# A change to a kernel

A Trainium2 kernel in Tile. Each change is traced through the code before it is run; then its result is given, and at the end why.

## The inputs

From the reference program:

~~~python
D_MODEL = 1024
BATCH = 1
SEQ = 1024
DEPTH = 2
DEC_BATCH = 8
DEC_SEQ = 8
PAST_LEN = 2048
PAGE_SIZE = 128
HEAD_DIM = 64
N_HEADS = 8
N_KV_HEADS = 2
GQA_GROUP = N_HEADS // N_KV_HEADS
D_ATTN = N_HEADS * HEAD_DIM
D_KV = N_KV_HEADS * HEAD_DIM
WINDOW = 128
BLOCK = 128
D_CONV = D_MODEL // 2
CONV_WIDTH = 31
POOL_WINDOWS = (2, 4, 8, 16)
N_POOL_GROUPS = len(POOL_WINDOWS)
POOL_GROUP_DIM = D_MODEL // N_POOL_GROUPS
POOL_BUF = max(POOL_WINDOWS) - 1
D_FF = -(-(8 * D_MODEL) // (3 * 256)) * 256
N_EVEN = (DEPTH + 1) // 2
N_ODD = DEPTH // 2
D_IN_EVEN = 2 * D_CONV + D_ATTN + 2 * D_KV
RMS_EPS = 1e-6
LN_EPS = 1e-5
NEG_INF = -1e30
kernel_name = 'hybrid_conv_swa_pool_decoder_step'
_drawn_inputs = setup_inputs
def setup_inputs(seed: int = 0) -> dict:
    key = jax.random.key(seed)
    ks = jax.random.split(key, 24)
    f32 = jnp.float32
    def nrm(k, shape, scale):
        return jax.random.normal(k, shape, f32) * scale
    win_buf = min(WINDOW, PAST_LEN)
    return {
        'x_prompt': nrm(ks[0], (BATCH, SEQ, D_MODEL), 1.0),
        'x_sample': nrm(ks[1], (DEC_BATCH, DEC_SEQ, D_MODEL), 1.0),
        'cache_conv': nrm(ks[2], (N_EVEN, DEC_BATCH, CONV_WIDTH - 1, D_CONV), 0.5),
        'cache_k': nrm(ks[3], (N_EVEN, DEC_BATCH, win_buf, N_KV_HEADS, HEAD_DIM), 1.0),
        'cache_v': nrm(ks[4], (N_EVEN, DEC_BATCH, win_buf, N_KV_HEADS, HEAD_DIM), 1.0),
        'state_pool': nrm(ks[5], (N_ODD, DEC_BATCH, POOL_BUF, D_MODEL), 1.0),
        'norm_mix': 1.0 + nrm(ks[6], (DEPTH, D_MODEL), 0.02),
        'norm_ffn': 1.0 + nrm(ks[7], (DEPTH, D_MODEL), 0.02),
        'w_in': nrm(ks[8], (N_EVEN, D_MODEL, D_IN_EVEN), D_MODEL ** -0.5),
        'q_norm': 1.0 + nrm(ks[9], (N_EVEN, HEAD_DIM), 0.02),
        'k_norm': 1.0 + nrm(ks[10], (N_EVEN, HEAD_DIM), 0.02),
        'sinks': nrm(ks[11], (N_EVEN, N_HEADS), 0.5),
        'w_dw': nrm(ks[12], (N_EVEN, CONV_WIDTH, D_CONV), CONV_WIDTH ** -0.5),
        'b_dw': nrm(ks[13], (N_EVEN, D_CONV), 0.02),
        'conv_norm_g': 1.0 + nrm(ks[14], (N_EVEN, D_CONV), 0.02),
        'conv_norm_b': nrm(ks[15], (N_EVEN, D_CONV), 0.02),
        'w_out': nrm(ks[16], (N_EVEN, D_CONV + D_ATTN, D_MODEL), (D_CONV + D_ATTN) ** -0.5),
        'w_pool': nrm(ks[17], (N_ODD, N_POOL_GROUPS, POOL_GROUP_DIM, POOL_GROUP_DIM), POOL_GROUP_DIM ** -0.5),
        'pool_scale': 1.0 + nrm(ks[18], (N_ODD, D_MODEL), 0.02),
        'w_gate': nrm(ks[19], (DEPTH, D_MODEL, D_FF), D_MODEL ** -0.5),
        'w_up': nrm(ks[20], (DEPTH, D_MODEL, D_FF), D_MODEL ** -0.5),
        'w_down': nrm(ks[21], (DEPTH, D_FF, D_MODEL), D_FF ** -0.5),
    }
def setup_inputs(seed=0):
    import zlib
    import numpy as np
    out = dict(_drawn_inputs(seed))
    spreads = {}
    factors = {'norm_ffn': 3.126,
     'q_norm': 25.55,
     'sinks': 165.458,
     'b_dw': 3.269,
     'conv_norm_g': 5.577,
     'conv_norm_b': 6.514,
     'pool_scale': 73.244}
    for name, (base, spread) in spreads.items():
        noise = np.random.default_rng([zlib.crc32(name.encode()), seed]).standard_normal(out[name].shape)
        drawn = base * np.exp(spread * noise) if base else spread * noise
        out[name] = __import__('jax').numpy.asarray(drawn.astype(out[name].dtype))
    for name, factor in factors.items():
        out[name] = (out[name] * factor).astype(out[name].dtype)
    return out
~~~

## The kernel

This version passes the check below. Parts that the changes do not touch are left out, as marked.

~~~python
from collections import deque
from contextlib import ExitStack
import numpy as np
import concourse.bass as bass
import concourse.tile as tile
from concourse import mybir
from concourse.masks import make_identity
F32 = mybir.dt.float32
F32R = mybir.dt.float32r
BF16 = mybir.dt.bfloat16
AF = mybir.ActivationFunctionType
ALU = mybir.AluOpType
AX = mybir.AxisListType
PSUM = bass.MemoryType.PSUM
P = 128
D = 1024
KT = D // P
SEQ = 1024
DEC = 8
NS = DEC * DEC
FF = 2816
FT = FF // P
CW = 31
HALO = CW - 1
CT = 4
HD = 64
NH = 8
WIN = 128
PB = 15
RMS_EPS = 1e-6
LN_EPS = 1e-5
NEG = -1e30
TW = 272
NC = 4
C0 = (0, 272, 544, 816)
PC = (272, 272, 272, 208)
HALF = (slice(0, 64), slice(64, 128))
IN_FIRST = ['a0', 'g0', 'k', 'a1', 'g1', 'v', 'q0', 'q1', 'q2', 'q3']
IN_FILL = ['a2', 'g2', 'a3', 'g3']
PRE = (False, False, True, True)
NT = 7
LAG = 4000.0
LEAD = 4
NP = FT // 2
PROD = ('B11', 'B21', 'T2', 'T1', 'T3', 'B22', 'T4')
PRM = {}
def _prm_layout():
    at = 0
    for name, n in (('norm_mix', 2 * KT), ('norm_ffn', 2 * KT), ('pool_scale', KT), ('w_dw', CT * CW), ('b_dw', CT),
                    ('cn_g', CT), ('cn_b', CT), ('qg', 1), ('kg', 1), ('sinks', NH), ('sink_rows', 1), ('rcnt', 4 * 16)):
        PRM[name] = at
        at += n
    return at
NPRM = _prm_layout()
def _units():
    u = [('in', n) for n in IN_FIRST + IN_FILL]
    u += [('out', k) for k in range(KT)]
    return u
UNITS = _units()
FFN = {}
# ... lines 61 to 64 left out
POOLW = len(UNITS) + len(FFN)
OUTW = POOLW + 2
def r32(ap):
    return ap.bitcast(F32)
class Paced:
    def __init__(self, engine, rate, fixed):
        self.engine, self.rate, self.fixed, self.t = engine, rate, fixed, 0.0
# ... lines 72 to 87 left out
class Weights:
    def __init__(self, nc, w_ap, raw_pool):
        self.nc, self.w, self.raw_pool = nc, w_ap, raw_pool
        self.slots = deque()
        self.loaded, self.next, self.ahead = deque(), 0, 1
        self.ready, self.todo, self.raws = deque(), deque(), {}
    def add_pool(self, pool, n, name):
        self.slots.extendleft((pool, f"{name}{i}") for i in range(n))
    def raw(self, i):
        t = self.raw_pool.tile([P, 1024], F32, tag="raw", name="raw")
        self.nc.sync.dma_start(out=t, in_=self.w[i])
        return t
    def slot(self):
        pool, nm = self.slots[0]
        self.slots.rotate(-1)
        hi = pool.tile([P, 1024], F32R, tag=nm + "h", name="whi")
        lo = pool.tile([P, 1024], F32R, tag=nm + "l", name="wlo")
        return hi, lo
    def load(self, convert=True):
        if self.next >= len(UNITS):
            return
# ... lines 109 to 114 left out
        def conv():
            self.S.activation(hi, raw, AF.Copy, scale=scale)
            if scale == 1.0:
                self.V.tensor_tensor(lo, raw, r32(hi), ALU.subtract)
            else:
                self.V.scalar_tensor_tensor(lo, raw, scale, r32(hi), ALU.mult, ALU.subtract)
# ... lines 121 to 123 left out
    def take(self, n):
        while len(self.loaded) < n + self.ahead and self.next < len(UNITS):
            self.load()
        return [self.loaded.popleft() for _ in range(n)]
    def split(self, src, n=1024):
        hi, lo = self.slot()
        self.S.activation(hi[:, :n], src[:, :n], AF.Copy)
        self.V.tensor_tensor(lo[:, :n], src[:, :n], r32(hi[:, :n]), ALU.subtract)
        self.ready.append((hi, lo))
    def gate_up(self, l, j):
        r = {}
        def get(n):
            if n not in r:
                r[n] = self.raw(FFN[l, j, n])
            return r[n]
        def sums():
            for n in ('A21', 'A22'):
                get(n)
            r['S1'] = self.sums.tile([P, 1024], F32, tag="S1", name="S1")
            self.V.tensor_tensor(r['S1'], r['A21'], r['A22'], ALU.add)
            self.V.tensor_tensor(r['A21'], r['A11'], r['A21'], ALU.subtract)
            self.V.tensor_tensor(r['A11'], r['S1'], r['A11'], ALU.subtract)
            self.split(r['A11'])
        def s4():
            self.V.tensor_tensor(r['A12'], r['A12'], r['A11'], ALU.subtract)
            self.split(r['A12'])
        return [lambda: self.split(get('A11')), lambda: self.split(get('A12')), sums, lambda: self.split(r['S1']),
                lambda: self.split(r['A21']), s4, lambda: self.split(r['A22'])]
    def down(self, l, j):
        return [lambda: self.split(self.raw(FFN[l, j, 'D0'])), lambda: self.split(self.raw(FFN[l, j, 'D1']))]
    def pool(self, g):
        def f():
            t = self.raw_pool.tile([P, 1024], F32, tag="raw", name="raw")
            self.nc.sync.dma_start(out=t[:, :512], in_=self.w[POOLW + g // 2][:, g % 2 * 512:g % 2 * 512 + 512])
            self.split(t, 512)
        return [f]
    def out(self, o):
        return [lambda: self.split(self.raw(OUTW + o))]
    def advance(self):
        while self.todo and len(self.ready) < LEAD:
            self.todo.popleft()()
    def get(self):
        if not self.ready:
            self.todo.popleft()()
        u = self.ready.popleft()
        self.advance()
        return u
def slot(pool, i, k, dtype=F32R):
    return pool.tile([P, k, 4 * TW // k], dtype, tag=f"x{i}", name=f"x{i}")
class Act:
    def __init__(self, pool, base):
        self.pool, self.base, self.t = pool, base, {}
    def pair(self, p):
        if p not in self.t:
            self.t[p] = tuple(slot(self.pool, self.base + 2 * p + i, 2) for i in range(2))
        return self.t[p]
    def whole(self, kt):
        return tuple(t[:, kt % 2, :] for t in self.pair(kt // 2))
    def __call__(self, kt, k):
        return tuple(t[:, kt % 2, k * TW:k * TW + TW] for t in self.pair(kt // 2))
def body(tc, I, O):
    with ExitStack() as ctx:
        ctx.enter_context(tc.manual_schedule(engines={mybir.EngineType.PE}))
        _body(ctx, tc, I, O)
def _body(ctx, tc, I, O):
    nc = tc.nc
    V, S, T, G = Paced(nc.vector, 1.04, 175), Paced(nc.scalar, 0.85, 190), Paced(nc.tensor, 0, 0), nc.gpsimd
    cp = ctx.enter_context(tc.tile_pool(name="const", bufs=1))
    xp = ctx.enter_context(tc.tile_pool(name="xp", bufs=1))
    tp = ctx.enter_context(tc.tile_pool(name="tp", bufs=1))
    wraw = ctx.enter_context(tc.tile_pool(name="wraw", bufs=4))
    wa = ctx.enter_context(tc.tile_pool(name="wa", bufs=1))
    ps_pool = tc.tile_pool(name="ps", bufs=8, space=PSUM)
    ps = ps_pool.__enter__()
    W = Weights(nc, I['w'], wraw)
    W.V, W.S = V, S
    W.add_pool(wa, 3, "wa")
    prm = cp.tile([P, NPRM], F32, name="prm")
    def pcol(name, i=0, n=1):
        return prm[:, PRM[name] + i:PRM[name] + i + n]
    spare = []
    def wide():
        return tp.tile([P, PB + 2 * TW + 1], F32, tag="t", bufs=NT, name="t")
    def both():
        return pair_of(wide())
    def pair_of(t):
        return t[:, :2 * TW].rearrange("p (c t) -> p c t", c=2)
    def tmp():
        if spare:
            return spare.pop()
        t = wide()
        spare.append(t[:, TW:2 * TW])
        return t[:, :TW]
    def small(n):
        return tp.tile([P, 8], F32, tag="sm", bufs=8, name="sm")[:, :n]
    def bank():
        return ps.tile([P, 512], F32, tag="ps", name="ps")
    def bank2():
        return pp.tile([P, 2, 512], F32, tag="pp", name="pp")[:, :, :TW]
    later, bg, bg1 = [], deque(), deque()
    def flush():
        todo, later[:] = list(later), []
        for f in todo:
            f()
        pump()
    def pump(slack=0.0):
        while (bg or bg1) and V.t < T.t + slack:
            (bg or bg1).popleft()()
        V.t = max(V.t, T.t - LAG)
    def mm3(out, pairs):
        n = len(pairs)
        for i, ((wh, wl), (xh, xl)) in enumerate(pairs):
            T.matmul(out=out, lhsT=wh, rhs=xh, start=i == 0, stop=False)
            T.matmul(out=out, lhsT=wh, rhs=xl, start=False, stop=False)
            T.matmul(out=out, lhsT=wl, rhs=xh, start=False, stop=i == n - 1)
        flush()
    def wcol(u, k):
        cs = slice(k * P, (k + 1) * P)
        return u[0][:, cs], u[1][:, cs]
    def split(dst, src):
        S.activation(dst[0], src, AF.Copy)
        V.tensor_tensor(dst[1], src, r32(dst[0]), ALU.subtract)
    def split_scaled(dst, src, g):
        S.activation(dst[0], src, AF.Identity, scale=g)
        V.scalar_tensor_tensor(dst[1], src, g, r32(dst[0]), ALU.mult, ALU.subtract)
    def rsqrt_of(r, p, e, then=None):
        r0 = wide()[:, :2 * TW]
        r0 = pair_of(r0) if len(r.shape) == 3 else r0[:, :TW]
        ev = (RMS_EPS, LN_EPS)[e]
        S.activation(r0, p, AF.Abs_reciprocal_sqrt, scale=-2.0, bias=eps[:, e:e + 1])
        S.activation(r, r0, AF.Square)
        def newton():
            V.scalar_tensor_tensor(r, p, -0.5 * ev, r, ALU.add, ALU.mult)
            V.scalar_tensor_tensor(r, r, 1.5, r0, ALU.add, ALU.mult)
            if then is not None:
                then()
        later.append(newton)
    RS, SQ = {}, {}
    def new_rs(h):
        RS[h] = tp.tile([P, 2, TW], F32, tag=f"rs{h}", bufs=1, name="rs")
    def feed(src, first, k=None):
        if first and not k:
            SQ[0] = tp.tile([P, 2, TW], F32, tag="ss", bufs=1, name="ss")
        dst = SQ[0] if k is None else SQ[0][:, k]
        if first:
            S.activation(dst, src, AF.Square)
        else:
            q = both() if k is None else tmp()
            S.activation(q, src, AF.Square)
            V.tensor_tensor(dst, dst, q, ALU.add)
    big = ctx.enter_context(tc.tile_pool(name="big", bufs=1))
    def large(i):
        return big.tile([P, 4, 2 * TW], F32, tag=f"g{i}", name=f"g{i}")
    ys = big.tile([P, CT, NS], F32, name="ys")
    conv = tc.tile_pool(name="conv", bufs=1, side="right")
    cvp = conv.__enter__()
    E = [cvp.tile([P, CT, HALO + 2 * TW], F32, name="ext"), large(1)]
    X = [Act(xp, 0), Act(xp, 8)]
    kv_pool = tc.tile_pool(name="kv", bufs=1)
    kvp = kv_pool.__enter__()
    kz = kvp.tile([P, 2, SEQ + NS], F32, name="kz")
    v_tok = kvp.tile([P, 9, P], F32, name="v_tok")
    v_rest = []
    x0_pool = tc.tile_pool(name="x0", bufs=1)
    x0p = x0_pool.__enter__()
    ones_d = cp.tile([P, P], F32, name="ones_d")
    V.memset(ones_d, -0.5 / D)
    eps = cp.tile([P, 2], F32, name="eps")
    V.memset(eps[:, 0:1], RMS_EPS)
    V.memset(eps[:, 1:2], LN_EPS)
    ones_h = cp.tile([P, P], F32, name="ones_h")
# ... lines 295 to 297 left out
    ident = cp.tile([P, P], F32, name="ident")
    make_identity(nc, ident)
    ones_v = cp.tile([P, P], F32, name="ones_v")
    V.memset(ones_v, -0.5 / 512)
    V.memset(E[0][:, :, 0:HALO], 0.0)
    x0h = [x0p.tile([P, KT, 2 * TW], F32, name=f"x0{h}") for h in range(2)]
# ... lines 304 to 313 left out
    G.memset(kz[0:HD, 1, :], 0.0)
    for kt in range(KT):
        if kt in (1, 4):
            w0.pop(0)()
        split_scaled(X[0](kt, 0), x0[0][:, kt, :], pcol('norm_mix', kt))
    def measure(c):
        if c % 2 == 0:
            new_rs(c // 2)
        rs, b = RS[c // 2][:, c % 2], bank()[:, :TW]
        if c == 0:
            T.matmul(out=b, lhsT=ones_d, rhs=SQ[0][:, 0], start=True, stop=True)
        else:
            for kt in range(KT):
                q = tmp()
                S.activation(q, x0[c][:, kt, :], AF.Square)
                T.matmul(out=b, lhsT=ones_d, rhs=q, start=kt == 0, stop=kt == KT - 1)
        rsqrt_of(rs, b, 0)
        def operands():
            for kt in range(KT):
                if PRE[c]:
                    V.tensor_tensor(x0[c][:, kt, :], x0[c][:, kt, :], rs, ALU.mult)
                split_scaled(X[c // 2](kt, c % 2), x0[c][:, kt, :], pcol('norm_mix', kt))
        if c:
            later.append(operands)
    def scaled(b, c):
        if PRE[c]:
            return b
        t = tmp()
        V.tensor_tensor(t, b, RS[c // 2][:, c % 2], ALU.mult)
        return t
    V.tensor_scalar(pcol('qg'), pcol('qg'), HD ** -0.5, None, ALU.mult)
    def conv_taps(ct, h):
        e, n, a = E[h][:, ct], (2 * TW, SEQ - 2 * TW)[h], []
        def tap(k):
            wk = pcol('w_dw', ct * CW + k)
            if k == CW - 1:
                a.append((cvp, tp)[h].tile([P, 2 * TW], F32, tag=f"ca{h}", bufs=1, name="ca")[:, :n])
                V.tensor_scalar(a[0], e[:, k:k + n], wk, pcol('b_dw', ct), ALU.mult, ALU.add)
            else:
                V.scalar_tensor_tensor(a[0] if k else e[:, 0:n], e[:, k:k + n], wk, a[0], ALU.mult, ALU.add)
            if h and k == 0:
                S.activation(e[:, n:n + NS], ys[:, ct], AF.Identity, bias=pcol('b_dw', ct))
        return [lambda k=k: tap(k) for k in reversed(range(CW))]
    def conv_sample(ct, es):
        w = pcol('w_dw', ct * CW, CW)
        def part(i):
            pr = wraw.tile([P, 1024], F32, tag="raw", name="raw")[:, :32 * CW]
            pr = pr.rearrange("p (t b k) -> p t b k", t=DEC, b=4)
            for t in range(DEC):
                V.tensor_tensor(pr[:, t], es[:, 4 * i:4 * i + 4, t:t + CW],
                                w.unsqueeze(1).broadcast_to([P, 4, CW]), ALU.mult)
            V.tensor_reduce(out=ys[:, ct].rearrange("p (i b t) -> p i t b", i=2, t=DEC)[:, i], in_=pr, axis=AX.X, op=ALU.add)
        return [lambda i=i: part(i) for i in range(2)]
    class Layer:
        def __init__(self, h):
            self.h = h
            e = [E[h][:, ct, 0:2 * TW] for ct in range(CT)]
            e2 = [pair_of(x) for x in e]
            mb = bank2()
            for ct in range(CT):
                for k in range(2):
                    T.matmul(out=mb[:, k], lhsT=ones_v, rhs=e2[ct][:, k], start=ct == 0, stop=ct == CT - 1)
            def center():
                sqs = []
                for ct in range(CT):
                    V.scalar_tensor_tensor(e2[ct], mb, 2.0, e2[ct], ALU.mult, ALU.add)
                    sq = both()
                    S.activation(sq, e2[ct], AF.Square)
                    sqs.append(sq)
                later.append(lambda: var(sqs))
            def var(sqs):
                vb = bank2()
                for ct in range(CT):
                    for k in range(2):
                        T.matmul(out=vb[:, k], lhsT=ones_v, rhs=sqs[ct][:, k], start=ct == 0, stop=ct == CT - 1)
                r = pair_of((cvp, tp)[h].tile([P, 2 * TW], F32, tag=f"ca{h}", bufs=1, name="ca"))
                rsqrt_of(r, vb, 1, lambda: out(r))
            def out(r):
                for ct in range(CT):
                    V.tensor_tensor(e2[ct], e2[ct], r, ALU.mult)
                    S.activation(e[ct], e[ct], AF.Silu, scale=pcol('cn_g', ct), bias=pcol('cn_b', ct))
            later.append(center)
    def conv_split(h, y):
        for p in range(2):
            split(y.pair(2 + p), E[h][:, 2 * p:2 * p + 2, 0:2 * TW])
    def project(u, c):
        b = bank()[:, :TW]
        mm3(b, [(wcol(u, k), X[c // 2](k, c % 2)) for k in range(KT)])
        return b
    class Glu:
        def __init__(self, ct):
            self.ct = ct
            self.es = cvp.tile([P, DEC, HALO + DEC], F32, tag="exts", bufs=2, name="exts")
            G.dma_start(out=self.es[:, :, 0:HALO], in_=I['cconv'][:, ct])
            self.u = W.take(2)
        def a(self, c):
            self.b = project(self.u[0], c)
        def g(self, c):
            b, bg_ = self.b, project(self.u[1], c)
            if self.ct == 0 and c == 0:
                measure(0)
            later.append(lambda: self.out(c, b, bg_))
        def out(self, c, b, bg_):
            ct, es, h, o = self.ct, self.es, c // 2, HALO + c % 2 * TW
            th = tmp()
            S.activation(th, scaled(bg_, c), AF.Tanh, scale=0.5)
            ar = scaled(b, c)
            pump(1300.0)
            V.scalar_tensor_tensor(E[h][:, ct, o:o + PC[c]], th[:, :PC[c]], 1.0, ar[:, :PC[c]], ALU.add, ALU.mult)
            if c == 1:
                S.activation(E[1][:, ct, 0:HALO], E[0][:, ct, 2 * TW:], AF.Copy)
                bg.extend(conv_taps(ct, 0))
            if c == NC - 1:
                V.scalar_tensor_tensor(es[:, :, HALO:], th[:, 208:272].rearrange("p (b t) -> p b t", b=DEC), 1.0,
                                       ar[:, 208:272].rearrange("p (b t) -> p b t", b=DEC), ALU.add, ALU.mult)
                bg.extend(conv_sample(ct, es))
                bg1.extend(conv_taps(ct, 1))
                G.dma_start(out=O['conv_p'][:, ct], in_=E[1][:, ct, SEQ - 2 * TW:SEQ - 2 * TW + HALO])
                G.dma_start(out=O['conv_s'][:, ct], in_=es[:, :, DEC:])
    def head_norm(b, c, dsts, g):
        us, sq = scaled(b, c), tmp()
        S.activation(sq, us, AF.Square)
        def fin():
            m = bank()[:, :TW]
            T.matmul(out=m, lhsT=ones_h, rhs=sq, start=True, stop=True)
            r = tmp()
            def out():
                for rows, dst in dsts:
                    V.scalar_tensor_tensor(dst, us[rows], g[rows], r[rows], ALU.mult, ALU.mult)
            rsqrt_of(r, m, 0, out)
        later.append(fin)
    def values(b, c):
        w, n = TW, 16 * c
        vt = kvp.tile([P, 48 + TW], F32, tag="vt", bufs=2, name="vt")
# ... lines 448 to 451 left out
        else:
            V.tensor_tensor(vt[:, n:n + w], b, RS[c // 2][:, c % 2], ALU.mult)
        v_rest.append(vt[:, 2 * P:2 * P + 16 * (c + 1)])
        if c == NC - 1:
            G.dma_start(out=O['v_p'], in_=vt[:, 128:256])
            G.dma_start(out=O['v_s'], in_=vt[:, 256:320])
        def fin():
            tb = bank()
            for j in range(2):
                T.transpose(out=tb[:, j * P:(j + 1) * P], in_=vt[:, j * P:(j + 1) * P], identity=ident)
            S.activation(v_tok[:, 2 * c:2 * c + 2, :], tb[:, :2 * P].rearrange("p (j d) -> p j d", d=P), AF.Copy)
            if c == NC - 1:
                tb = bank()
                T.transpose(out=tb[0:NS, 0:P], in_=vt[:, 256:320], identity=ident)
                S.activation(v_tok[0:NS, 8, :], tb[0:NS, 0:P], AF.Copy)
        later.append(fin)
    def heads(name, u, c):
        b = project(u, c)
        o = C0[c]
        if name == 'k':
            head_norm(b, c, [(HALF[kv], kz[HALF[kv], kv, o:o + TW]) for kv in range(2)], pcol('kg'))
        elif name == 'v':
            values(b, c)
        else:
            head_norm(b, c, [(slice(0, P), Q[c // 2][:, int(name[1]), c % 2 * TW:c % 2 * TW + TW])], pcol('qg'))
    gl = Glu(0)
    u, = W.take(1)
    for c in range(NC):
        gl.a(c)
        if c == 0:
            for kt in range(KT):
                feed(x0[0][:, kt, :], kt == 0, 0)
        gl.g(c)
        if c + 1 < NC:
            measure(c + 1)
        if c == 0:
            w0.pop(0)()
        heads('k', u, c)
    flush()
    x0_pool.__exit__(None, None, None)
    att = tc.tile_pool(name="att", bufs=1)
    ap = att.__enter__()
    Q = [ap.tile([P, 4, 2 * TW], F32, name="q0"), large(0)]
    q4 = ap.tile([P, 4, P], F32, name="q4")
    bias = ap.tile([P, NH, 2 * P], BF16, name="bias")
    bias_s = ap.tile([P, 4, 192], BF16, name="bias_s")
    for i in range(2):
        bt = ap.tile([P, 4, 256], F32, tag="P", bufs=2, name="P")
        nc.sync.dma_start(out=bt, in_=I['bias'][:, 4 * i:4 * i + 4])
        S.activation(bias[:, 4 * i:4 * i + 4], bt, AF.Copy)
    bt = ap.tile([P, 4, 256], F32, tag="P", bufs=2, name="P")
    nc.sync.dma_start(out=bt[:, :, :192], in_=I['bias_s'])
    S.activation(bias_s, bt[:, :, :192], AF.Copy)
    qbd = ap.tile([P, DEC, 2, 32], F32, name="qbd")
    G.memset(qbd, 0.0)
    for name in IN_FIRST[3:]:
        if name[0] == 'a':
            gl = Glu(int(name[1]))
            for c in range(NC):
                gl.a(c)
                gl.g(c)
        elif name[0] != 'g':
            u, = W.take(1)
            for c in range(NC):
                heads(name, u, c)
    def q_block(n):
        o = n * P - 2 * TW
        if n < 4:
            return Q[0][:, :, n * P:(n + 1) * P]
        return q4 if n == 4 else Q[1][:, :, o:o + P]
    fill = deque()
    for ct in (2, 3):
        gl = []
        def open_glu(ct=ct, gl=gl):
            gl.append(Glu(ct))
        for c in range(NC):
            def fa(c=c, gl=gl, open_glu=open_glu):
                if not gl:
                    open_glu()
                gl[0].a(c)
            fill.append(fa)
            fill.append(lambda c=c, gl=gl: gl[0].g(c))
    def filler():
        if fill:
            fill.popleft()()
        else:
            flush()
    G.dma_start(out=O['k_old'], in_=I['ck_nat'])
    G.dma_start(out=O['v_old'], in_=I['cv_nat'])
    ck = ap.tile([P, DEC, P], F32, tag="P", bufs=2, name="P")
    nc.sync.dma_start(out=ck, in_=I['ck'])
    cv = ap.tile([P, DEC, P], F32, tag="PT", bufs=2, name="PT")
    nc.sync.dma_start(out=cv, in_=I['cv'])
    filler()
    filler()
    S.activation(q4[:, :, 0:32], Q[0][:, :, 4 * P:2 * TW], AF.Copy)
    S.activation(q4[:, :, 32:P], Q[1][:, :, 0:96], AF.Copy)
    k_new = ap.tile([P, P], F32, name="k_new")
    for kv, rows in enumerate(HALF):
        G.dma_start(out=O['k_p'][rows], in_=kz[rows, kv, SEQ - P:SEQ])
        G.dma_start(out=O['k_s'][rows], in_=kz[rows, kv, SEQ:])
# ... lines 553 to 562 left out
        def over():
            V.tensor_tensor(den, den, es_, ALU.add)
            V.reciprocal(den, den)
            for g in range(n):
                S.activation(pt[:, g, :w], pt[:, g, :w], AF.Identity, scale=den[:, g:g + 1])
# ... lines 568 to 572 left out
    p_s = ap.tile([P, 4, 192], F32, tag="P", bufs=2, name="P")
# ... lines 574 to 579 left out
        T.matmul(out=b[:, P:2 * P], lhsT=qbd[:, 2 * t:2 * t + 2].rearrange("p b v r -> p (b v r)"), rhs=k_new,
                 start=True, stop=True)
        V.tensor_tensor_reduce(out=p_s[:, t, 0:192], in0=b[:, 0:192], in1=bias_s[:, t, :], scale=1.0, scalar=pcol('sink_rows'),
                               op0=ALU.add, op1=ALU.max, accum_out=m_s[:, t:t + 1])
    softmax(p_s, m_s, pcol('sink_rows').broadcast_to([P, 4]), 4, 192)
    filler()
    pts = ap.tile([P, 2, 512], F32, tag="PT", bufs=2, name="PT")
    tb, tb2 = bank(), bank()
    for t in range(4):
        T.transpose(out=tb[:, t * P:(t + 1) * P], in_=p_s[:, t, 0:P], identity=ident)
        T.transpose(out=tb2[0:NS, t * P:(t + 1) * P], in_=p_s[:, t, P:192], identity=ident)
    S.activation(pts[:, 0, :], tb, AF.Copy)
    V.tensor_copy(pts[0:NS, 1, :], tb2[0:NS, :])
    def sample_out():
        av = bank()
        for b in range(DEC):
            T.matmul(out=av[:, b * 64:b * 64 + 64], lhsT=cv[:, b, :], rhs=pts[:, 0, b * 64:b * 64 + 64], start=b == 0,
                     stop=False, skip_group_check=True)
        T.matmul(out=av, lhsT=v_tok[0:NS, 8, :], rhs=pts[0:NS, 1, :], start=False, stop=True, skip_group_check=True)
        for kv in range(2):
            rows = slice(kv * HD, kv * HD + HD)
            src = av[rows, :].rearrange("p (b v g t) -> p v g b t", b=DEC, v=2, g=4)[:, kv]
            dst = q_s[rows].rearrange("p g (b t) -> p g b t", b=DEC)
            for g in range(4):
                S.activation(dst[:, g], src[:, g], AF.Copy)
    steps = [(n, gp) for n in range(8) for gp in range(2)]
    probs, pts_of, avs = {}, {}, {}
    def scores(i):
        n, gp = steps[i]
        nk = P if n == 0 else 2 * P
        pt = probs[i] = ap.tile([P, 4, 256], F32, tag="P", bufs=2, name="P")
        m = small(4)
        for gi in range(2):
            g = 2 * gp + gi
            b = bank().rearrange("p (v k) -> p v k", v=2)
            T.matmul(out=b[:, :, :nk], lhsT=q_block(n)[:, g], rhs=kz[:, :, (n + 1) * P - nk:(n + 1) * P],
                     start=True, stop=True)
            for kv in range(2):
                V.tensor_tensor_reduce(out=pt[:, 2 * gi + kv, :nk], in0=b[:, kv, :nk], in1=bias[:, 2 * g + kv, 256 - nk:],
                                       scale=1.0, scalar=pcol('sinks', 2 * g + kv), op0=ALU.add, op1=ALU.max,
                                       accum_out=m[:, 2 * gi + kv:2 * gi + kv + 1])
        softmax(pt, m, pcol('sinks', gp * 4, 4), 4, nk)
    def turn(i):
        n, gp = steps[i]
        pt = probs.pop(i)
        ptt = pts_of[i] = ap.tile([P, 2, 2, 2, P], F32, tag="PT", bufs=2, name="PT")
        for j in range(1 if n == 0 else 2):
            tb = bank()
            for x in range(4):
                T.transpose(out=tb[:, x * P:(x + 1) * P], in_=pt[:, x, j * P:(j + 1) * P], identity=ident)
            S.activation(ptt[:, j], tb.rearrange("p (g v q) -> p v g q", g=2, v=2), AF.Copy)
    def values_out(i):
# ... lines 632 to 636 left out
        for j in range(nh):
            for kv, rows in enumerate(HALF):
                T.matmul(out=av[rows, gp * 256:gp * 256 + 256], lhsT=v_tok[:, n + 1 - nh + j, rows],
                         rhs=ptt[:, j, kv].rearrange("p g q -> p (g q)"), start=j == 0, stop=j == nh - 1,
                         skip_group_check=True)
        if gp == 1:
            av = av.rearrange("p (g q) -> p g q", g=4)
            if n == 4:
                S.activation(Q[0][:, :, 4 * P:2 * TW], av[:, :, 0:32], AF.Copy)
                S.activation(Q[1][:, :, 0:96], av[:, :, 32:P], AF.Copy)
            else:
                S.activation(q_block(n), av, AF.Copy)
    scores(0)
    filler()
    sample_out()
    scores(1)
    def attn_split(h, y):
        for p in range(2):
            split(y.pair(p), Q[h][:, 2 * p:2 * p + 2, :])
    for i in range(16):
        if i != 15:
            filler()
        if i == 13:
            Y = Act(xp, 0)
            attn_split(0, Y)
        turn(i)
        if i + 2 < 16:
            scores(i + 2)
        values_out(i)
    while fill:
        filler()
    att.__exit__(None, None, None)
    kv_pool.__exit__(None, None, None)
    ps_pool.__exit__(None, None, None)
    pp = ctx.enter_context(tc.tile_pool(name="pp", bufs=4, space=PSUM))
    rp = ctx.enter_context(tc.tile_pool(name="res", bufs=1))
    wb = ctx.enter_context(tc.tile_pool(name="wb", bufs=1))
    W.add_pool(wb, 3, "wb")
    W.ahead = 2
    res = [[rp.tile([P, 4, 2 * TW], F32, name=f"res{i}") for i in range(2)], None]
    def rt(h, o):
        return res[h][o // 4][:, o % 4]
    for i in range(2):
        nc.sync.dma_start(out=res[0][i], in_=I['x0'][:, 4 * i:4 * i + 4])
    def finish(h, k=None):
        if not k:
            new_rs(h)
        b = bank2()
        for i in range(2) if k is None else (k,):
            T.matmul(out=b[:, i], lhsT=ones_d, rhs=SQ[0][:, i], start=True, stop=True)
        rsqrt_of(RS[h] if k is None else RS[h][:, k], b if k is None else b[:, k], 0)
    def operands(h, goff):
        x, n = {}, {}
        def value(m, i):
            n[m] = slot(xp, i, 4, F32)
            return n[m]
        def norm(m, i, k, q):
            value(m, i)
            for j in range(4):
                kt = 4 * q + j
                V.scalar_tensor_tensor(n[m][:, j], pair_of(rt(h, kt))[:, k], pcol('norm_ffn', goff + kt), RS[h][:, k],
                                       ALU.mult, ALU.mult)
        def cut(m, i):
            x[m] = slot(xp, i, 4), slot(xp, i + 1, 4)
            split(x[m], n[m])
        def diff(m, a, b, i):
            out = n[i] if i in n else value(m, i)
            V.tensor_tensor(out, n[a], n[b], ALU.subtract)
            n[m] = out
        def job(f, *a):
            return lambda: f(*a)
        first = [job(norm, 'B11', 0, 0, 0), job(cut, 'B11', 2), job(norm, 'B21', 14, 0, 1), job(cut, 'B21', 4)]
        rest = [job(norm, 'B12', 1, 1, 0), job(diff, 'T1', 'B12', 'B11', 12), job(norm, 'B22', 10, 1, 1),
                job(diff, 'T2', 'B22', 'T1', 13), job(cut, 'T2', 6), job(cut, 'T1', 8), job(diff, 'T4', 'B21', 'T2', 0),
                job(diff, 'T3', 'B22', 'B12', 'B12'), job(cut, 'B22', 12), job(cut, 'T3', 10), job(cut, 'T4', 14)]
        return x, deque(first), deque(rest)
    ua = W.take(4)
    for o in range(KT):
        b = bank2()
        for k in range(2):
            mm3(b[:, k], [(wcol(u, o), Y(j, k)) for j, u in enumerate(ua)])
        V.tensor_tensor(pair_of(rt(0, o)), b, pair_of(rt(0, o)), ALU.add)
        if o == 1:
            while bg:
                bg.popleft()()
            later.append(lambda: Layer(0))
    W.ahead = 0
    uc = W.take(4)
    while later:
        flush()
    conv_split(0, Y)
    build = deque()
    for k in range(2):
        for o in range(KT):
            b = bank2()
            mm3(b[:, k], [(wcol(u, o), Y(4 + j, k)) for j, u in enumerate(uc)])
            r = pair_of(rt(0, o))[:, k]
            V.tensor_tensor(r, b[:, k], r, ALU.add)
            feed(r, o == 0, k)
            if k and o in (0, 1):
                if o:
                    flush()
                else:
                    finish(0, 0)
            elif k and build:
                build.popleft()()
            if k and o == 1:
                X, build, rest = operands(0, 0)
    build.extend(rest)
    finish(0, 1)
    flush()
    while build:
        build.popleft()()
    conv.__exit__(None, None, None)
    hp = ctx.enter_context(tc.tile_pool(name="h", bufs=1, side="right"))
    W.sums = hp
    hist = [hp.tile([P, 16 + PB + TW], F32, name=f"hist{i}") for i in range(2)]
# ... lines 754 to 756 left out
    halo = hp.tile([P, KT, PB], F32, name="halo")
    V.memset(halo, 0.0)
    def product(out, w, x, s, start, stop):
        for kt in range(4):
            wh, wl = (t[:, s * 512 + kt * P:s * 512 + kt * P + P] for t in w)
            xh, xl = (t[:, kt, :] for t in x)
            T.matmul(out=out, lhsT=wh, rhs=xh, start=start and kt == 0, stop=False, skip_group_check=True)
            T.matmul(out=out, lhsT=wh, rhs=xl, start=False, stop=False, skip_group_check=True)
            T.matmul(out=out, lhsT=wl, rhs=xh, start=False, stop=stop and kt == 3, skip_group_check=True)
    def gate_up(x):
        h = [[hp.tile([P, 2, TW], F32R, tag="h" + n, bufs=4, name="h" + n) for n in 'hl'] for _ in range(2)]
        def keep(src):
            t = both()
            S.activation(t, src, AF.Copy)
            return t
        def act(f, k, src, kept):
            if kept is None:
                g = both()
                S.activation(g[:, 0], src[:, 0], AF.Silu)
                V.tensor_tensor(g[:, 0], src[:, 1], g[:, 0], ALU.mult)
            else:
                g = kept
                V.tensor_tensor(g, src, g, ALU.add)
                S.activation(g[:, 0], g[:, 0], AF.Silu)
                V.tensor_tensor(g[:, 0], g[:, 0], g[:, 1], ALU.mult)
            split((h[k][0][:, f, :], h[k][1][:, f, :]), g[:, 0])
        def step(i, dst=None):
            w = W.get()
            start = dst is None
            if start:
                dst = bank2()
            for s in range(2):
                product(dst[:, s], w, x[PROD[i]], s, start, True)
            flush()
            return dst
        a = step(0)
# ... lines 793 to 804 left out
        act(1, 0, a, None)
        flush()
        return h
    def down(half, h, after=None, beside=()):
        for d in range(2):
            w = W.get()
            for o in range(4):
                b = bank2()
                for k in range(2):
                    for f in range(2):
# ... lines 815 to 819 left out
                oo = 4 * d + o
                r = pair_of(rt(half, oo))
                V.tensor_tensor(r, b, r, ALU.add)
                if after is not None:
                    after(half, oo)
                if beside:
                    beside.popleft()()
                flush()
    def project_out(half, y):
        for o in range(KT):
            w, b = W.get(), bank2()
            for k in range(2):
                mm3(b[:, k], [(wcol(w, j), y(j, k)) for j in range(KT)])
            r = pair_of(rt(half, o))
            V.tensor_tensor(r, b, r, ALU.add)
            feed_res(half, o)
    def feed_res(half, o):
        feed(pair_of(rt(half, o)), o == 0)
    def sums(e, g, n):
        cur, wd = e, 1
        for lev in range(g + 1):
            lo = PB - (2 ** (g + 1) - 2 * wd)
            nx = wide()[:, :DEC * (PB + n)].rearrange("p (b t) -> p b t", b=DEC)
            V.tensor_tensor(nx[:, :, lo:], cur[:, :, lo:], cur[:, :, lo - wd:PB + n - wd], ALU.add)
            cur, wd = nx, 2 * wd
        return cur, 1.0 / wd
    def pool_in(c, g):
        x = slot(xp, c % 2, 4)
        r, n = RS[c // 2][:, c % 2], PC[c]
        for k in range(2):
            kt = 2 * g + k
            gain, src = pcol('norm_mix', KT + kt), pair_of(rt(c // 2, kt))[:, c % 2]
            e, d = ext[k], tmp()
            S.activation(e[:, 0:PB], halo[:, kt, :], AF.Copy)
            V.scalar_tensor_tensor(e[:, PB:PB + n], src[:, :n], gain, r[:, :n], ALU.mult, ALU.mult)
            S.activation(halo[:, kt, :], e[:, n:n + PB], AF.Copy)
            s, inv = wide(), 0.5 / 2 ** g
            w = 2 * 2 ** g
            if g == 0:
                V.tensor_tensor(s[:, PB:PB + n], e[:, PB:PB + n], e[:, PB - 1:PB - 1 + n], ALU.add)
            else:
                V.tensor_tensor_scan(s[:, 0:PB + n], e[:, 0:PB + n], hist[k][:, 16 - w:16 - w + PB + n], 0.0,
                                     ALU.add, ALU.subtract)
            V.scalar_tensor_tensor(d[:, 0:n], s[:, PB:PB + n], inv, e[:, PB:PB + n], ALU.mult, ALU.subtract)
            if c == 0:
                t = hp.tile([P, 16], F32, tag="s16", bufs=2, name="s16")
                V.tensor_tensor(t, s[:, PB:PB + 16], pcol('rcnt', 16 * g, 16), ALU.mult)
                V.tensor_tensor(d[:, 0:16], t, e[:, PB:PB + 16], ALU.subtract)
            if c == NC - 1:
                es = wide()[:, :DEC * (PB + DEC)].rearrange("p (b t) -> p b t", b=DEC)
                G.dma_start(out=es[:, :, 0:PB], in_=I['spool'][:, kt])
                V.scalar_tensor_tensor(es[:, :, PB:], src[:, n:].rearrange("p (b t) -> p b t", b=DEC), gain,
                                       r[:, n:].rearrange("p (b t) -> p b t", b=DEC), ALU.mult, ALU.mult)
                s, inv = sums(es, g, DEC)
                V.scalar_tensor_tensor(d[:, n:].rearrange("p (b t) -> p b t", b=DEC), s[:, :, PB:], inv,
                                       es[:, :, PB:], ALU.mult, ALU.subtract)
                G.dma_start(out=O['pool_s'][:, kt], in_=es[:, :, DEC:])
            split((x[:, k, :], x[:, 2 + k, :]), d)
        if c == NC - 1 and g == 3:
            G.dma_start(out=O['pool_p'], in_=halo)
        return x
    def pool_mix(half, g, xs, w):
        for o in range(2):
            b = bank2()
            for c, x in enumerate(xs):
                for k in range(2):
                    cs = slice((k * 2 + o) * P, (k * 2 + o + 1) * P)
                    T.matmul(out=b[:, c], lhsT=w[0][:, cs], rhs=x[:, k, :], start=k == 0, stop=False)
                    T.matmul(out=b[:, c], lhsT=w[0][:, cs], rhs=x[:, 2 + k, :], start=False, stop=False)
                    T.matmul(out=b[:, c], lhsT=w[1][:, cs], rhs=x[:, k, :], start=False, stop=k == 1)
            oo = 2 * g + o
            r = pair_of(rt(half, oo))
            V.scalar_tensor_tensor(r, b, pcol('pool_scale', oo), r, ALU.mult, ALU.add)
            feed_res(half, oo)
    def emit_y(h, o):
        if o % 2 == 1:
            nc.sync.dma_start(out=O[f'y{h}'][:, o - 1:o + 1, :], in_=res[h][o // 4][:, o % 4 - 1:o % 4 + 1])
    POOL_AT = {2: 0, 4: 1, 6: 2, 8: 3}
    def plan(l, pooled, mixed=False):
        for j in range(NP):
            W.todo.extend(W.gate_up(l, j))
            if j == NP - 1 and mixed:
                for o in range(KT):
                    W.todo.extend(W.out(o))
            if j:
                W.todo.extend(W.down(l, j - 1))
            if pooled and j in POOL_AT:
                W.todo.extend(W.pool(POOL_AT[j]))
        W.todo.extend(W.down(l, NP - 1))
    def half_pass(l, half, x, pooled, after, following, mixed=False):
        last, ds = None, None
        steps = deque()
        for j in range(NP):
            if pooled is not None and j == 1:
                finish(pooled)
                flush()
            if pooled is not None and j in POOL_AT:
                ds = [pool_in(c, POOL_AT[j]) for c in (2 * pooled, 2 * pooled + 1)]
            if mixed and j == NP - 2:
                while bg1:
                    bg1.popleft()()
                later.append(lambda: Layer(1))
            h = gate_up(x)
            if j == NP - 1 and mixed:
                while later:
                    flush()
                y = Act(xp, 0)
                attn_split(1, y)
                conv_split(1, y)
                res[1] = [large(0), large(1)]
                for i in range(2):
                    nc.sync.dma_start(out=res[1][i], in_=I['x1'][:, 4 * i:4 * i + 4])
                project_out(1, y)
            if j == NP - 1 and following is not None:
                nx, *parts = operands(*following)
                for p in parts:
                    steps.extend(p)
                if mixed:
                    steps.extendleft([flush, lambda: finish(1)])
            if j:
                down(half, last, beside=steps)
            if pooled is not None and j in POOL_AT:
                pool_mix(pooled, POOL_AT[j], ds, W.get())
            if pooled is not None and j == NP - 2:
                finish(pooled)
                flush()
            last = h
        down(half, last, after, beside=steps)
        while steps:
            steps.popleft()()
        return nx if following is not None else None
    plan(0, False, True)
    plan(0, True)
    plan(1, True)
    plan(1, False)
    W.advance()
    X = half_pass(0, 0, X, None, feed_res, (1, 0), mixed=True)
    X = half_pass(0, 1, X, 0, feed_res, (0, KT))
    X = half_pass(1, 0, X, 1, emit_y, (1, KT))
    half_pass(1, 1, X, None, emit_y, None)
_OUT = {'conv_p': (P, CT, HALO), 'conv_s': (P, CT, DEC, HALO), 'k_p': (P, P), 'v_p': (P, P), 'k_s': (P, NS), 'v_s': (P, NS),
        'k_old': (DEC, 120, P), 'v_old': (DEC, 120, P), 'pool_p': (P, KT, PB), 'pool_s': (P, KT, DEC, PB),
        'y0': (P, KT, 2 * TW), 'y1': (P, KT, 2 * TW)}
def layout(inp):
    f = np.float32
    A = {}
# ... lines 966 to 969 left out
    def kcols(w):
        return w.reshape(KT, P, P).transpose(1, 0, 2).reshape(P, KT * P)
# ... lines 972 to 975 left out
    for u in UNITS:
        if u[0] == 'in':
            n = u[1]
            if n[0] == 'a':
                w = w_in[:, int(n[1]) * P:int(n[1]) * P + P]
            elif n[0] == 'g':
                w = w_in[:, 512 + int(n[1]) * P:512 + int(n[1]) * P + P]
            elif n[0] == 'q':
                j = int(n[1])
                w = np.concatenate([w_in[:, 1024 + j * HD:1024 + (j + 1) * HD], w_in[:, 1024 + (4 + j) * HD:1024 + (5 + j) * HD]], 1)
            elif n == 'k':
                w = w_in[:, 1536:1664]
            else:
                w = w_in[:, 1664:1792]
            units.append(kcols(w))
        elif u[0] == 'out':
            k = u[1]
            units.append(heads[:, k].reshape(P, D) if k < 4 else w_out[(k - 4) * P:(k - 3) * P])
    for l in range(2):
        wg, wu, wd = inp['w_gate'][l], inp['w_up'][l], inp['w_down'][l]
# ... lines 996 to 1001 left out
    for u in range(2):
        w = inp['w_pool'][0][2 * u:2 * u + 2]
        units.append(w.reshape(2, 2, P, 256).transpose(2, 0, 1, 3).reshape(P, 1024))
    rows = [heads[:, k].reshape(P, D) for k in range(4)] + [w_out[k * P:(k + 1) * P] for k in range(4)]
    units += [np.concatenate([r[:, o * P:(o + 1) * P] for r in rows], 1) for o in range(KT)]
    A['w'] = np.stack(units)
    def cols(v):
        return v.reshape(-1, P).T
    prm = np.zeros((P, NPRM), f)
    def put(name, a):
        prm[:, PRM[name]:PRM[name] + a.shape[1]] = a
# ... lines 1013 to 1019 left out
    put('qg', np.tile(inp['q_norm'][0], 2)[:, None])
    put('kg', np.tile(inp['k_norm'][0], 2)[:, None])
    put('sinks', np.tile(inp['sinks'][0].reshape(2, 4).T.reshape(1, NH), (P, 1)))
    put('sink_rows', np.tile(np.repeat(inp['sinks'][0], DEC), 2)[:, None])
    pos = np.arange(16)
    put('rcnt', np.tile(np.concatenate([1.0 / np.minimum(w, pos + 1) for w in (2, 4, 8, 16)]).astype(f)[None], (P, 1)))
# ... lines 1026 to 1055 left out
    def kv_s(old, new):
        new = new.T.reshape(DEC, DEC, P)
        return c(np.concatenate([old, new], 1).reshape(1, DEC, WIN, 2, HD))
# ... lines 1059 to 1065 left out
def kernel(**inputs):
    import concourse.bacc as bacc
    from concourse.bass_utils import run_bass_kernel_spmd
    arrays = layout({k: np.asarray(v) for k, v in inputs.items()})
    nc = bacc.Bacc("TRN2", target_bir_lowering=False, num_devices=1, dynamic_dma_scratch_size=2048)
    ins = {k: nc.dram_tensor(k, a.shape, F32, kind="ExternalInput").ap() for k, a in arrays.items()}
    outs = {k: nc.dram_tensor("o_" + k, s, F32, kind="ExternalOutput").ap() for k, s in _OUT.items()}
    with tile.TileContext(nc) as tc:
        body(tc, ins, outs)
    r = run_bass_kernel_spmd(nc, [arrays], core_ids=[0])
    return unlayout({k: r.results[0]["o_" + k] for k in _OUT})
~~~

## The check

Each version is built for the chip and then run in the instruction-level simulator with its race detector on. The run must end, and the outputs must be finite and agree with the reference within bounds. A version can fail by a data race, a semaphore race, a deadlock, NaN or inf, wrong values, a read of memory that it has not written, or a refusal by the build. The simulator fills memory that was never written with NaN and refuses most reads of bytes that still belong to an earlier tile. Tile gives a tile its slot at its first write; tiles of one tag take their slots in the order in which the code first writes them, while other ready work may be reordered; a deadlock over slots is found when the kernel is built.

## Change 1, to the kernel above

~~~diff
--- before.py
+++ after.py
@@ -220,14 +220,14 @@
         return ps.tile([P, 512], F32, tag="ps", name="ps")
     def bank2():
         return pp.tile([P, 2, 512], F32, tag="pp", name="pp")[:, :, :TW]
-    later, bg, bg1 = [], deque(), deque()
+    later, bg, bg1, hold = [], deque(), deque(), []
     def flush():
         todo, later[:] = list(later), []
         for f in todo:
             f()
         pump()
     def pump(slack=0.0):
-        while (bg or bg1) and V.t < T.t + slack:
+        while (bg or bg1 and not hold) and V.t < T.t + slack:
             (bg or bg1).popleft()()
         V.t = max(V.t, T.t - LAG)
     def mm3(out, pairs):
@@ -369,10 +369,19 @@
             self.h = h
             e = [E[h][:, ct, 0:2 * TW] for ct in range(CT)]
             e2 = [pair_of(x) for x in e]
-            mb = bank2()
-            for ct in range(CT):
-                for k in range(2):
-                    T.matmul(out=mb[:, k], lhsT=ones_v, rhs=e2[ct][:, k], start=ct == 0, stop=ct == CT - 1)
+            def mean(src):
+                if h:
+                    a = both()
+                    V.tensor_tensor(a, src[0], src[1], ALU.add)
+                    for x in src[2:]:
+                        V.tensor_tensor(a, a, x, ALU.add)
+                    src = [a]
+                b = bank2()
+                for i, x in enumerate(src):
+                    for k in range(2):
+                        T.matmul(out=b[:, k], lhsT=ones_v, rhs=x[:, k], start=i == 0, stop=i == len(src) - 1)
+                return b
+            mb = mean(e2)
             def center():
                 sqs = []
                 for ct in range(CT):
@@ -382,10 +391,7 @@
                     sqs.append(sq)
                 later.append(lambda: var(sqs))
             def var(sqs):
-                vb = bank2()
-                for ct in range(CT):
-                    for k in range(2):
-                        T.matmul(out=vb[:, k], lhsT=ones_v, rhs=sqs[ct][:, k], start=ct == 0, stop=ct == CT - 1)
+                vb = mean(sqs)
                 r = pair_of((cvp, tp)[h].tile([P, 2 * TW], F32, tag=f"ca{h}", bufs=1, name="ca"))
                 rsqrt_of(r, vb, 1, lambda: out(r))
             def out(r):
@@ -484,8 +490,10 @@
         gl.g(c)
         if c + 1 < NC:
             measure(c + 1)
+            flush()
         if c == 0:
             w0.pop(0)()
+    for c in range(NC):
         heads('k', u, c)
     flush()
     x0_pool.__exit__(None, None, None)
@@ -654,7 +662,7 @@
         for p in range(2):
             split(y.pair(p), Q[h][:, 2 * p:2 * p + 2, :])
     for i in range(16):
-        if i != 15:
+        if i not in (2, 6, 10, 15):
             filler()
         if i == 13:
             Y = Act(xp, 0)
@@ -710,6 +718,7 @@
                 job(diff, 'T2', 'B22', 'T1', 13), job(cut, 'T2', 6), job(cut, 'T1', 8), job(diff, 'T4', 'B21', 'T2', 0),
                 job(diff, 'T3', 'B22', 'B12', 'B12'), job(cut, 'B22', 12), job(cut, 'T3', 10), job(cut, 'T4', 14)]
         return x, deque(first), deque(rest)
+    hold.append(True)
     ua = W.take(4)
     for o in range(KT):
         b = bank2()
@@ -843,6 +852,12 @@
             V.tensor_tensor(nx[:, :, lo:], cur[:, :, lo:], cur[:, :, lo - wd:PB + n - wd], ALU.add)
             cur, wd = nx, 2 * wd
         return cur, 1.0 / wd
+    es2 = {}
+    def history(g):
+        t = tp.tile([P, 2 * TW], F32, tag="ca1", bufs=1, name="es")[:, :2 * DEC * (PB + DEC)]
+        es2[g] = t.rearrange("p (k b t) -> p k b t", k=2, b=DEC)
+        for k in range(2):
+            G.dma_start(out=es2[g][:, k, :, 0:PB], in_=I['spool'][:, 2 * g + k])
     def pool_in(c, g):
         x = slot(xp, c % 2, 4)
         r, n = RS[c // 2][:, c % 2], PC[c]
@@ -866,8 +881,7 @@
                 V.tensor_tensor(t, s[:, PB:PB + 16], pcol('rcnt', 16 * g, 16), ALU.mult)
                 V.tensor_tensor(d[:, 0:16], t, e[:, PB:PB + 16], ALU.subtract)
             if c == NC - 1:
-                es = wide()[:, :DEC * (PB + DEC)].rearrange("p (b t) -> p b t", b=DEC)
-                G.dma_start(out=es[:, :, 0:PB], in_=I['spool'][:, kt])
+                es = es2[g][:, k]
                 V.scalar_tensor_tensor(es[:, :, PB:], src[:, n:].rearrange("p (b t) -> p b t", b=DEC), gain,
                                        r[:, n:].rearrange("p (b t) -> p b t", b=DEC), ALU.mult, ALU.mult)
                 s, inv = sums(es, g, DEC)
@@ -892,7 +906,9 @@
             V.scalar_tensor_tensor(r, b, pcol('pool_scale', oo), r, ALU.mult, ALU.add)
             feed_res(half, oo)
     def emit_y(h, o):
-        if o % 2 == 1:
+        if h and o > 3:
+            nc.sync.dma_start(out=O[f'y{h}'][:, o, :], in_=rt(h, o))
+        elif o % 2 == 1:
             nc.sync.dma_start(out=O[f'y{h}'][:, o - 1:o + 1, :], in_=res[h][o // 4][:, o % 4 - 1:o % 4 + 1])
     POOL_AT = {2: 0, 4: 1, 6: 2, 8: 3}
     def plan(l, pooled, mixed=False):
@@ -913,6 +929,8 @@
             if pooled is not None and j == 1:
                 finish(pooled)
                 flush()
+            if pooled == 1 and j + 1 in POOL_AT:
+                history(POOL_AT[j + 1])
             if pooled is not None and j in POOL_AT:
                 ds = [pool_in(c, POOL_AT[j]) for c in (2 * pooled, 2 * pooled + 1)]
             if mixed and j == NP - 2:
@@ -948,6 +966,7 @@
         while steps:
             steps.popleft()()
         return nx if following is not None else None
+    hold.clear()
     plan(0, False, True)
     plan(0, True)
     plan(1, True)
~~~

### Trace

1. The diff, hunk by hunk.
 - `hold` joins `later, bg, bg1`, and `pump` now drains `bg1` only while `hold` is empty.
 - `Layer` gets `mean(src)`. For h=1 it adds four [P,2,272] views into one `both()` tile (tag "t", 7 slots), then runs two matmuls into a `bank2()` instead of eight.
 - `flush()` follows `measure(c + 1)`, and `heads('k', u, c)` moves to its own loop.
 - The attention loop skips `filler()` at i = 2, 6, 10 and 15.
 - `hold.append(True)` comes before `ua = W.take(4)`, and `hold.clear()` before the plans.
 - `history(g)` takes a tile of tag "ca1" (tp, one slot) for the pool state. `pool_in` reads `es2[g][:, k]`.
 - `emit_y` sends h=1, o>3 one row at a time.

2. First trips of the input loop. At c=0, `gl.g(0)` projects, and `measure(0)` appends newton(0). `out(0)` is appended, then `measure(1)` appends newton(1) and operands(1). The new flush runs them in that order, so `RS[0][:,0]` is final before `scaled(bg_, 0)` reads it, and X[0](kt,1) is written before `gl.a(1)` reads it. At c=2, operands(3) is flushed before `gl.a(3)`. At c=3 nothing is flushed in the loop; out(3) runs in the flush of the first `heads('k')` projection. The x0 pool closes after that loop and a flush, and the remaining head callbacks do not read x0.

3. Do the moved k heads still find their operands? X[0] and X[1] hold separate tags x0..x15 that nothing rewrites before attention. RS[0] and RS[1] are complete. Four consecutive heads of one unit is the shape the q heads already have: `us`, `sq`, then `r`, `r0` in the next flush. Each older "t" tile is freed by callbacks emitted before the eighth tile is needed. For c=0 the tag-"t" sequence is r0(0), four tiles of squares, r0(1), then th; the next needs a freed slot, and newton(0), the last reader of r0(0), stands ahead of it.

4. Filler count. `fill` holds 2 x 4 x 2 = 16 items. Printed calls before the loop: two after `cv`, one after `softmax(p_s...)`, one after `scores(0)`, hence 4. The loop now makes 12 calls (0,1,3,4,5,7,8,9,11,12,13,14), so 16 on the printed lines. Item 12 is the last for X[0] and runs at i=9. At i=13 `attn_split(0, Y)` overwrites x0..x3, when 15 items are done and the remaining one reads X[1] only. That overwrite is safe.

5. Does a skipped filler leave a softmax unfinished before `turn`? If `over` is deferred (the deciding lines are left out), `scores(4)` is emitted at i=2 and flushed by the projection at i=3, ahead of turn(4). `scores(3)`, emitted at i=1, is flushed at i=3 before turn(3). The same spacing holds around 6 and 10. `scores(15)`, at i=13, is flushed at i=14. Two softmaxes can be pending at once; the number of `small` tiles per softmax is left out, so their exact use of the eight "sm" slots cannot be counted.

6. Where does the last Glu callback run? By the printed count, item 16 is `gl[0].g(3)` of ct=3, at i=14. Its projection flushes and then `later.append(lambda: self.out(...))`. No printed line flushes before `ps_pool.__exit__`. The callback then runs in the first `mm3` of the `ua` loop and reads `b` and `bg_`, tiles of the closed ps pool, after matmuls into the first `bank2()` were issued. Is that a read of another tile's bytes? The release of a tile depends on all its accessors, gathered from the whole trace. The matmul into the reused banks would then wait for the two reads. Those reads need only earlier PE work, RS-scaled operands and a "t" slot, so no cycle forms. Whether the builder refuses an access after a pool's exit is not shown; lines inside `softmax` and `values_out` that might flush are left out. This stays the main doubt.

7. What that late callback leaves behind: it extends `bg` with the sample convolution and `bg1` with taps of h=1, and issues its DMAs. Its `cvp` tiles are still open. `bg` is drained at o == 1 by `while bg`, before `Layer(0)` is queued, so the sample convolution that this callback left is complete before its h=1 tap with k == 0 reads `ys`.

8. `hold`: the condition parses as `bg or (bg1 and not hold)`, and the pop takes bg first, so with hold set and bg empty the loop ends. The held taps are drained at `while bg1` in j == NP - 2, before `Layer(1)`. They use E[1] (big) and "ca1" (tp), both open after `conv.__exit__`.

9. `mean` for h=1: E[1] views have 544 columns, 480 taps plus 64 sample columns, all written. The sum times -0.5/512 equals the earlier accumulation. One group per bank, start and stop on the single pass. VectorE operands are SBUF, and the reader of `mb` takes one PSUM input. In `var`, four squares plus `a` make five of seven slots. Could kept tiles in `gate_up` block `a`? That takes kept tiles live across `var`; the schedule of `keep` is left out, though `var` runs by the third step. The squares are now freed by the adds, so `r0` has slots.

10. `history` for pooled == 1: j = 1, 3, 5, 7 allocate for g = 0..3, each before `pool_in` at j + 1. Only c == 3 reads it, which belongs to that pass. Size 2 x 8 x 23 = 368 of 544 columns. Columns 0..14 come from the DMA, the rest from VectorE before `sums` reads. The single slot passes on after the readers and the `pool_s` DMA of the previous g, all emitted before the next allocation. Earlier "ca1" users ended in the first pass.

11. `emit_y`: for h=1, rows 1 and 3 send pairs 0-1 and 2-3, rows 4..7 go singly; all eight are covered once and each is final when `after` runs.

12. Weighing. The riskiest access is the late `out` reading the ps banks across the pool's exit. It is closed by the release depending on every accessor, which makes the first `bank2()` matmul wait. No printed line gives a wrong value or a cycle. The forecast is a pass, with a refusal or stale read at that pool boundary as the chief alternative.

Verdict before the run: it passes the check (chance of passing: 56 in 100).

### Result

The version passed the check.

## Why change 1 passed

A near version read memory that it had not written, or went out of bounds:

~~~text
RuntimeError: Attempt to read data for sbuf tensor x0_143 (id: 28) accessed memory that's uninitialized
~~~

From that version to this one:

~~~diff
--- before.py
+++ after.py
@@ -491,4 +491,5 @@
         if c + 1 < NC:
             measure(c + 1)
+            flush()
         if c == 0:
             w0.pop(0)()
~~~

The weakest place is the input loop once `heads('k', u, c)` has moved out. `measure(c + 1)` only queues `operands` on `later`. Those callbacks write chunk c + 1 of X through `split_scaled(X[c // 2](kt, c % 2), ...)`. The next trip opens with `gl.a(c)`, and `mm3` emits all its matmuls before its own closing `flush()`.

In the original kernel `heads('k', u, c)` stood between the two. Its projection read chunk c, already written, and its `flush()` ran `operands` for c + 1. With the heads moved, the added `flush()` after `measure(c + 1)` takes over that job. At c = 0 it runs newton(0), out(0), newton(1) and operands(1), so columns 272 to 543 of each X[0] row are written before `gl.a(1)` reads them.

The near version differs by that line alone. At c = 1 its first matmul reads the high part of `X[0](0, 1)`, a quarter of the tile that `slot` names `x0`, while only chunk 0 is written. The message names `x0_143` as uninitialized. It does not name the reading instruction; that matmul is likely the one.

The deciding rule, that a matmul's read of a tile must follow a write of it in the traced program, comes from the code and the message. Tile orders accesses that the code emits; it does not supply a write emitted later.

On a chip. No chip run of this version is shown, and a pass in the simulator leaves that open.

The trace in hindsight. The forecast was right. Step 2 decided it: it lists the flush order and says the operands are written before `gl.a(1)`.

Step 3 is false in "r0(0), four tiles of squares, r0(1), then th": on the printed lines the seven `tmp()` calls in `feed` leave a spare half, the eight squares leave another, and `th` takes that one. The seventh new tile is opened by `scaled(bg_, 0)`. Step 8 is too narrow in "The held taps are drained at `while bg1`": `hold.clear()` stands before the first `half_pass`, so `pump` may emit held taps from j = 0 on, and `while bg1` takes only what is left.

Steps 4, 5, 6 and 9 rest partly on left-out lines. The pass settles their doubts for the build and the simulator only; it does not show whether the late `out` in step 6 really crosses the pool exit. Step 12 names that access as riskiest, whereas the near run shows the operand read.

To carry over. When a call that also flushes deferred callbacks is moved out of a loop, list the writes those callbacks make and check that another flush emits them before the next trip's first read.
